# Start-up of the first feed-forward block: weight fetch order, transpose banks and the timing of the first RMS norm

A Trainium2 kernel in Tile, reviewed for correctness before it was run.

## The reference

~~~python
import jax
import jax.numpy as jnp
from jax import lax
import numpy as np
D_MODEL = 1024
BATCH = 1
SEQ = 256
DEPTH = 2
HEAD_DIM = 64
D_FF = 2816
RMS_EPS = 1e-6
Q_BLOCK = 128
NEG_INF = -1e30
LRU_WIDTH = 768
LRU_BLOCKS = 6
LRU_BLOCK_W = LRU_WIDTH // LRU_BLOCKS
CONV_WIDTH = 4
LRU_C = 8.0
NSA_HEADS = 12
NSA_KV_HEADS = 3
NSA_GROUP = NSA_HEADS // NSA_KV_HEADS
NSA_Q_W = NSA_HEADS * HEAD_DIM
NSA_KV_W = NSA_KV_HEADS * HEAD_DIM
CMP_BLOCK = 32
CMP_STRIDE = 16
CMP_HIDDEN = 256
SEL_BLOCK = 64
SEL_TOPN = 16
WIN = 512
FORCE_SCORE = 1e9
DIL_GROUPS = ((128, 1), (512, 4), (2048, 16))
DIL_HEADS_PER_GROUP = 4
DIL_HEADS = DIL_HEADS_PER_GROUP * len(DIL_GROUPS)
DIL_W = DIL_HEADS * HEAD_DIM
DIL_OUT_W = DIL_HEADS_PER_GROUP * HEAD_DIM
DIL_PAD = max(w for w, _ in DIL_GROUPS)
IN_SPLITS = (LRU_WIDTH, LRU_WIDTH,
             NSA_Q_W,
             NSA_KV_W, NSA_KV_W,
             NSA_KV_W, NSA_KV_W,
             NSA_KV_W, NSA_KV_W,
             NSA_HEADS * 3,
             DIL_W, DIL_W, DIL_W,
             D_MODEL, D_MODEL, D_MODEL)
IN_WIDTH = sum(IN_SPLITS)
IN_OFFSETS = tuple(int(o) for o in np.cumsum(IN_SPLITS)[:-1])
kernel_name = 'hybrid_rglru_nsa_dilated_macaron'
def rms_norm(x, g):
    xf = x.astype(jnp.float32)
    y = xf * lax.rsqrt(jnp.mean(xf * xf, axis=-1, keepdims=True) + RMS_EPS)
    return (y * g.astype(jnp.float32)).astype(x.dtype)
def swiglu(x, w1, w3, w2):
    return (jax.nn.silu(x @ w1) * (x @ w3)) @ w2
def masked_softmax(s, mask):
    s = jnp.where(mask, s, NEG_INF)
    m = jnp.max(s, axis=-1, keepdims=True)
    e = jnp.where(mask, jnp.exp(s - m), 0.0)
    den = jnp.maximum(jnp.sum(e, axis=-1, keepdims=True), 1e-30)
    return e / den, m + jnp.log(den)
def causal_conv(x, w, b):
    S_ = x.shape[1]
    xp = jnp.pad(x, ((0, 0), (CONV_WIDTH - 1, 0), (0, 0)))
    out = b
    for j in range(CONV_WIDTH):
        out = out + w[j] * xp[:, j:j + S_]
    return out
def rg_lru(x, w_a, b_a, w_i, b_i, lam):
    B_, S_, _ = x.shape
    xf = x.astype(jnp.float32)
    xb = xf.reshape(B_, S_, LRU_BLOCKS, LRU_BLOCK_W)
    r = jax.nn.sigmoid(jnp.einsum('bshi,hij->bshj', xb, w_a.astype(jnp.float32)).reshape(B_, S_, LRU_WIDTH) + b_a)
    i = jax.nn.sigmoid(jnp.einsum('bshi,hij->bshj', xb, w_i.astype(jnp.float32)).reshape(B_, S_, LRU_WIDTH) + b_i)
    log_a = -LRU_C * r * jax.nn.softplus(-lam.astype(jnp.float32))
    a = jnp.exp(log_a)
    u = jnp.sqrt(-jnp.expm1(2.0 * log_a)) * (i * xf)
    def combine(c1, c2):
        a1, b1 = c1
        a2, b2 = c2
        return a1 * a2, a2 * b1 + b2
    _, h = lax.associative_scan(combine, (a, u), axis=1)
    return h.astype(x.dtype)
def nsa_attention(q, k_cmp, v_cmp, k_slc, v_slc, k_win, v_win, gate_logits,
                  cmp_pos_k, cmp_pos_v, cmp_k_w1, cmp_k_w2, cmp_v_w1, cmp_v_w2):
    B_, S_ = q.shape[0], q.shape[1]
    scale = HEAD_DIM ** -0.5
    q = q.reshape(B_, S_, NSA_KV_HEADS, NSA_GROUP, HEAD_DIM)
    gates = jax.nn.sigmoid(gate_logits.astype(jnp.float32)).reshape(B_, S_, NSA_KV_HEADS, NSA_GROUP, 3)
    def to_heads(t):
        return t.reshape(B_, S_, NSA_KV_HEADS, HEAD_DIM)
    n_cmp = (S_ - CMP_BLOCK) // CMP_STRIDE + 1
    cmp_idx = np.arange(n_cmp)[:, None] * CMP_STRIDE + np.arange(CMP_BLOCK)[None, :]
    def compress(kv, pos, w1, w2):
        blocks = to_heads(kv)[:, cmp_idx] + pos[None, None, :, None, :]
        blocks = jnp.transpose(blocks, (0, 1, 3, 2, 4)).reshape(B_, n_cmp, NSA_KV_HEADS, CMP_BLOCK * HEAD_DIM)
        return jax.nn.gelu(blocks @ w1) @ w2
    kc = compress(k_cmp, cmp_pos_k, cmp_k_w1, cmp_k_w2)
    vc = compress(v_cmp, cmp_pos_v, cmp_v_w1, cmp_v_w2)
    cmp_end = jnp.asarray(np.arange(n_cmp) * CMP_STRIDE + CMP_BLOCK - 1, jnp.int32)
    n_sel = S_ // SEL_BLOCK
    n_top = min(SEL_TOPN, n_sel)
    sel_of_cmp = jax.nn.one_hot(jnp.asarray(np.arange(n_cmp) * CMP_STRIDE // SEL_BLOCK, jnp.int32),
                                n_sel, dtype=jnp.float32)
    sel_blk = jnp.arange(n_sel, dtype=jnp.int32)
    ks_t = jnp.transpose(to_heads(k_slc), (0, 2, 1, 3))
    vs_t = jnp.transpose(to_heads(v_slc), (0, 2, 1, 3))
    gather_rows = jax.vmap(jax.vmap(lambda src, idx: src[idx]))
    kw_p = jnp.pad(to_heads(k_win), ((0, 0), (WIN, 0), (0, 0), (0, 0)))
    vw_p = jnp.pad(to_heads(v_win), ((0, 0), (WIN, 0), (0, 0), (0, 0)))
    def block(qb):
        start = qb * Q_BLOCK
        t = start + jnp.arange(Q_BLOCK, dtype=jnp.int32)
        qq = lax.dynamic_slice_in_dim(q, start, Q_BLOCK, axis=1)
        gg = lax.dynamic_slice_in_dim(gates, start, Q_BLOCK, axis=1)
        s_c = jnp.einsum('bqkgd,bckd->bkgqc', qq, kc).astype(jnp.float32) * scale
        p_c, _ = masked_softmax(s_c, cmp_end[None, :] <= t[:, None])
        o_c = jnp.einsum('bkgqc,bckd->bqkgd', p_c.astype(vc.dtype), vc)
        imp = jnp.einsum('bkgqc,cn->bkqn', p_c, sel_of_cmp)
        cur = (t // SEL_BLOCK)[:, None]
        imp = jnp.where((sel_blk[None, :] == cur) | (sel_blk[None, :] == 0), FORCE_SCORE,
                        jnp.where(sel_blk[None, :] > cur, -1.0, imp))
        _, top = lax.top_k(imp, n_top)
        n_keys = n_top * SEL_BLOCK
        kpos = (top[..., None] * SEL_BLOCK + jnp.arange(SEL_BLOCK, dtype=jnp.int32)).reshape(
            B_, NSA_KV_HEADS, Q_BLOCK * n_keys)
        k_sel = gather_rows(ks_t, kpos).reshape(B_, NSA_KV_HEADS, Q_BLOCK, n_keys, HEAD_DIM)
        v_sel = gather_rows(vs_t, kpos).reshape(B_, NSA_KV_HEADS, Q_BLOCK, n_keys, HEAD_DIM)
        kpos = kpos.reshape(B_, NSA_KV_HEADS, 1, Q_BLOCK, n_keys)
        s_s = jnp.einsum('bqkgd,bkqnd->bkgqn', qq, k_sel).astype(jnp.float32) * scale
        p_s, _ = masked_softmax(s_s, kpos <= t[:, None])
        o_s = jnp.einsum('bkgqn,bkqnd->bqkgd', p_s.astype(v_sel.dtype), v_sel)
        k_w = lax.dynamic_slice_in_dim(kw_p, start, WIN + Q_BLOCK, axis=1)
        v_w = lax.dynamic_slice_in_dim(vw_p, start, WIN + Q_BLOCK, axis=1)
        wpos = start - WIN + jnp.arange(WIN + Q_BLOCK, dtype=jnp.int32)
        dist = t[:, None] - wpos[None, :]
        s_w = jnp.einsum('bqkgd,bskd->bkgqs', qq, k_w).astype(jnp.float32) * scale
        p_w, _ = masked_softmax(s_w, (dist >= 0) & (dist < WIN) & (wpos[None, :] >= 0))
        o_w = jnp.einsum('bkgqs,bskd->bqkgd', p_w.astype(v_w.dtype), v_w)
        o = gg[..., 0:1] * o_c + gg[..., 1:2] * o_s + gg[..., 2:3] * o_w
        return o.reshape(B_, Q_BLOCK, NSA_Q_W).astype(q.dtype)
    out = lax.map(block, jnp.arange(S_ // Q_BLOCK, dtype=jnp.int32))
    return jnp.transpose(out, (1, 0, 2, 3)).reshape(B_, S_, NSA_Q_W)
def dilated_attention(q, k, v):
    B_, S_ = q.shape[0], q.shape[1]
    scale = HEAD_DIM ** -0.5
    n_grp = len(DIL_GROUPS)
    shp = (B_, S_, n_grp, DIL_HEADS_PER_GROUP, HEAD_DIM)
    q = q.reshape(shp)
    pad = ((0, 0), (DIL_PAD, 0), (0, 0), (0, 0), (0, 0))
    k_p = jnp.pad(k.reshape(shp), pad)
    v_p = jnp.pad(v.reshape(shp), pad)
    def block(qb):
        start = qb * Q_BLOCK
        t = start + jnp.arange(Q_BLOCK, dtype=jnp.int32)
        qq = lax.dynamic_slice_in_dim(q, start, Q_BLOCK, axis=1)
        outs, lses = [], []
        for gi, (window, dil) in enumerate(DIL_GROUPS):
            n_keys = window // dil + 1
            kpos = t[:, None] - dil * jnp.arange(n_keys, dtype=jnp.int32)[None, :]
            idx = (kpos + DIL_PAD).reshape(-1)
            kg = jnp.take(k_p[:, :, gi], idx, axis=1).reshape(B_, Q_BLOCK, n_keys, DIL_HEADS_PER_GROUP, HEAD_DIM)
            vg = jnp.take(v_p[:, :, gi], idx, axis=1).reshape(B_, Q_BLOCK, n_keys, DIL_HEADS_PER_GROUP, HEAD_DIM)
            s = jnp.einsum('bqhd,bqnhd->bhqn', qq[:, :, gi], kg).astype(jnp.float32) * scale
            p, lse = masked_softmax(s, kpos >= 0)
            outs.append(jnp.einsum('bhqn,bqnhd->bqhd', p.astype(vg.dtype), vg))
            lses.append(jnp.transpose(lse[..., 0], (0, 2, 1)))
        wts = jax.nn.softmax(jnp.stack(lses, axis=-1), axis=-1)
        o = jnp.sum(jnp.stack(outs, axis=-1) * wts[:, :, :, None, :], axis=-1)
        return o.reshape(B_, Q_BLOCK, DIL_OUT_W).astype(q.dtype)
    out = lax.map(block, jnp.arange(S_ // Q_BLOCK, dtype=jnp.int32))
    return jnp.transpose(out, (1, 0, 2, 3)).reshape(B_, S_, DIL_OUT_W)
def hybrid_mixer(h, w_in, conv_w, conv_b, lru_wa, lru_ba, lru_wi, lru_bi, lru_lambda,
                 cmp_pos_k, cmp_pos_v, cmp_k_w1, cmp_k_w2, cmp_v_w1, cmp_v_w2,
                 w_up_a, w_up_b, w_up_c, w_out):
    (a_x, a_gate, b_q, b_kc, b_vc, b_ks, b_vs, b_kw, b_vw, b_gate,
     c_q, c_k, c_v, m_a, m_b, m_c) = jnp.split(h @ w_in, list(IN_OFFSETS), axis=-1)
    y_a = rg_lru(causal_conv(a_x, conv_w, conv_b), lru_wa, lru_ba, lru_wi, lru_bi, lru_lambda)
    y_a = (y_a * jax.nn.gelu(a_gate)) @ w_up_a
    y_b = nsa_attention(b_q, b_kc, b_vc, b_ks, b_vs, b_kw, b_vw, b_gate,
                        cmp_pos_k, cmp_pos_v, cmp_k_w1, cmp_k_w2, cmp_v_w1, cmp_v_w2) @ w_up_b
    y_c = dilated_attention(c_q, c_k, c_v) @ w_up_c
    merged = jax.nn.sigmoid(m_a) * y_a + jax.nn.sigmoid(m_b) * y_b + jax.nn.sigmoid(m_c) * y_c
    return merged @ w_out
def _normal(key, shape, scale):
    return jax.random.normal(key, shape, jnp.float32) * scale
def setup_inputs(seed: int = 0) -> dict:
    key = jax.random.key(seed)
    k = jax.random.split(key, 32)
    L = DEPTH
    a_lo, a_hi = 0.9 ** (1.0 / LRU_C), 0.999 ** (1.0 / LRU_C)
    a0 = jax.random.uniform(k[13], (L, LRU_WIDTH), jnp.float32, a_lo, a_hi)
    flat = CMP_BLOCK * HEAD_DIM
    return {
        'x': _normal(k[0], (BATCH, SEQ, D_MODEL), 1.0),
        'ffn1_norm': 1.0 + _normal(k[1], (L, D_MODEL), 0.01),
        'ffn1_w1': _normal(k[2], (L, D_MODEL, D_FF), D_MODEL ** -0.5),
        'ffn1_w3': _normal(k[3], (L, D_MODEL, D_FF), D_MODEL ** -0.5),
        'ffn1_w2': _normal(k[4], (L, D_FF, D_MODEL), D_FF ** -0.5),
        'mix_norm': 1.0 + _normal(k[5], (L, D_MODEL), 0.01),
        'w_in': _normal(k[6], (L, D_MODEL, IN_WIDTH), D_MODEL ** -0.5),
        'conv_w': _normal(k[7], (L, CONV_WIDTH, LRU_WIDTH), CONV_WIDTH ** -0.5),
        'conv_b': _normal(k[8], (L, LRU_WIDTH), 0.01),
        'lru_wa': _normal(k[9], (L, LRU_BLOCKS, LRU_BLOCK_W, LRU_BLOCK_W), LRU_BLOCK_W ** -0.5),
        'lru_ba': _normal(k[10], (L, LRU_WIDTH), 0.01),
        'lru_wi': _normal(k[11], (L, LRU_BLOCKS, LRU_BLOCK_W, LRU_BLOCK_W), LRU_BLOCK_W ** -0.5),
        'lru_bi': _normal(k[12], (L, LRU_WIDTH), 0.01),
        'lru_lambda': jnp.log(a0) - jnp.log1p(-a0),
        'cmp_pos_k': _normal(k[14], (L, CMP_BLOCK, HEAD_DIM), 0.1),
        'cmp_pos_v': _normal(k[15], (L, CMP_BLOCK, HEAD_DIM), 0.1),
        'cmp_k_w1': _normal(k[16], (L, flat, CMP_HIDDEN), flat ** -0.5),
        'cmp_k_w2': _normal(k[17], (L, CMP_HIDDEN, HEAD_DIM), CMP_HIDDEN ** -0.5),
        'cmp_v_w1': _normal(k[18], (L, flat, CMP_HIDDEN), flat ** -0.5),
        'cmp_v_w2': _normal(k[19], (L, CMP_HIDDEN, HEAD_DIM), CMP_HIDDEN ** -0.5),
        'w_up_a': _normal(k[20], (L, LRU_WIDTH, D_MODEL), LRU_WIDTH ** -0.5),
        'w_up_b': _normal(k[21], (L, NSA_Q_W, D_MODEL), NSA_Q_W ** -0.5),
        'w_up_c': _normal(k[22], (L, DIL_OUT_W, D_MODEL), DIL_OUT_W ** -0.5),
        'w_out': _normal(k[23], (L, D_MODEL, D_MODEL), D_MODEL ** -0.5),
        'ffn2_norm': 1.0 + _normal(k[24], (L, D_MODEL), 0.01),
        'ffn2_w1': _normal(k[25], (L, D_MODEL, D_FF), D_MODEL ** -0.5),
        'ffn2_w3': _normal(k[26], (L, D_MODEL, D_FF), D_MODEL ** -0.5),
        'ffn2_w2': _normal(k[27], (L, D_FF, D_MODEL), D_FF ** -0.5),
        'final_norm': 1.0 + _normal(k[28], (D_MODEL,), 0.01),
    }
def reference(x, ffn1_norm, ffn1_w1, ffn1_w3, ffn1_w2, mix_norm, w_in, conv_w, conv_b,
              lru_wa, lru_ba, lru_wi, lru_bi, lru_lambda, cmp_pos_k, cmp_pos_v,
              cmp_k_w1, cmp_k_w2, cmp_v_w1, cmp_v_w2, w_up_a, w_up_b, w_up_c, w_out,
              ffn2_norm, ffn2_w1, ffn2_w3, ffn2_w2, final_norm):
    for l in range(DEPTH):
        x = x + 0.5 * swiglu(rms_norm(x, ffn1_norm[l]), ffn1_w1[l], ffn1_w3[l], ffn1_w2[l])
        x = x + hybrid_mixer(rms_norm(x, mix_norm[l]), w_in[l], conv_w[l], conv_b[l],
                             lru_wa[l], lru_ba[l], lru_wi[l], lru_bi[l], lru_lambda[l],
                             cmp_pos_k[l], cmp_pos_v[l], cmp_k_w1[l], cmp_k_w2[l],
                             cmp_v_w1[l], cmp_v_w2[l], w_up_a[l], w_up_b[l], w_up_c[l], w_out[l])
        x = x + 0.5 * swiglu(rms_norm(x, ffn2_norm[l]), ffn2_w1[l], ffn2_w3[l], ffn2_w2[l])
    return rms_norm(x, final_norm)
_drawn_inputs = setup_inputs
def setup_inputs(seed=0):
    import zlib
    import numpy as np
    out = dict(_drawn_inputs(seed))
    spreads = {}
    factors = {'ffn1_norm': 8.0,
     'mix_norm': 8.0,
     'conv_b': 8.07,
     'lru_ba': 31.514,
     'lru_bi': 27.687,
     'cmp_pos_k': 8.0,
     'ffn2_norm': 59.818,
     'final_norm': 165.864,
     'cmp_pos_v': 30.785}
    for name, (base, spread) in spreads.items():
        noise = np.random.default_rng([zlib.crc32(name.encode()), seed]).standard_normal(out[name].shape)
        drawn = base * np.exp(spread * noise) if base else spread * noise
        out[name] = jnp.asarray(drawn.astype(out[name].dtype))
    for name, factor in factors.items():
        out[name] = (out[name] * factor).astype(out[name].dtype)
    return out
~~~

## The kernel before

This version passed the check below.

Parts that the change does not touch are left out, as marked.

~~~python
from collections import deque
from contextlib import ExitStack
from functools import partial
import numpy as np
import concourse.bass as bass
import concourse.tile as tile
from concourse import bacc, mybir
from concourse._compat import with_exitstack
F32 = mybir.dt.float32
F32R = mybir.dt.float32r
BF16 = mybir.dt.bfloat16
AF = mybir.ActivationFunctionType
OP = mybir.AluOpType
AX = mybir.AxisListType
D = 1024
S = 256
L = 2
FF = 2816
EPS = 1e-6
SCALE = 0.125
BIG = -1e30
DELAY = 3
UPS = (("a", 0), ("a", 1), ("b", 0), ("c", 0), ("b", 1), ("c", 1))
SHARE = {"a": 0.0, "k": 1.3, "q": 1.1, "v": 1.1, "d": 1.5, "m": 1.4, "u": 1.2}
LOOK = 2
GELU_C = 0.7978845608028654
GELU_S = 0.044715 ** 0.5
HEADS = (0, 4, 1, 5, 2, 6, 3, 7, 8, 9, 10, 11)
# ... lines 29 to 33 left out
CHUNKS = {
# ... lines 35 to 43 left out
BY_CHANNEL = {n for n in CHUNKS if n[0] in "akq" or n in ("d0", "d1", "d2", "d3", "d4", "d5")}
WIDTH = {n: len(c) for n, c in CHUNKS.items()}
W_IN_OFF = {}
# ... lines 47 to 50 left out
C_ID = 0
C_MASK = 128
C_CADD = C_MASK + 4 * 256
C_C01 = C_CADD + 30
C_BLK = C_C01 + 30
C_END = C_BLK + 4
# ... lines 57 to 77 left out
def lay_out(inp):
# ... lines 79 to 90 left out
    for n, cols in CHUNKS.items():
        k = 4 if n in BY_CHANNEL else 2
        w = inp["w_in"][:, :, list(cols)].reshape(L, 8 // k, k, 128, WIDTH[n]).transpose(0, 1, 3, 2, 4)
        parts.append(w.reshape(L, -1))
    a["w_in"] = np.concatenate(parts, axis=1)
    for n in "abc":
# ... lines 97 to 120 left out
def trunk(ctx, tc, T, out, depth=L):
    nc = tc.nc
    V, A, PE, G = nc.vector, nc.scalar, nc.tensor, nc.gpsimd
    cpool = ctx.enter_context(tc.tile_pool(name="consts", bufs=1))
    wpool = ctx.enter_context(tc.tile_pool(name="weights", bufs=4))
    big = ctx.enter_context(tc.tile_pool(name="big", bufs=14))
    work = ctx.enter_context(tc.tile_pool(name="work", bufs=2))
    accp = ctx.enter_context(tc.tile_pool(name="acc", bufs=3, space=bass.MemoryType.PSUM))
    stp = ctx.enter_context(tc.tile_pool(name="st", bufs=4, space=bass.MemoryType.PSUM))
    op_ = ctx.enter_context(tc.tile_pool(name="o", bufs=1, space=bass.MemoryType.PSUM))
    def acc():
        t = accp.tile([128, 512], F32, name="acc", tag="acc")
        return t
    def st(*shape):
        t = stp.tile([128] + list(shape), F32, name="st", tag="st")
        return t
    def slot(*shape, dt=F32):
        t = big.tile([128] + list(shape), dt, name="b", tag="b")
        return t
    x = cpool.tile([128, 2, D], F32, name="x")
    cst = cpool.tile([128, C_END], F32, name="cst")
    ident = cst[:, C_ID:C_ID + 128]
    A.dma_start(cst[:, :C_MASK], T["consts"][:, :C_MASK])
    def resident(n, shape, q=G):
        t = cpool.tile([128] + shape, F32, name=n)
# ... lines 146 to 153 left out
    def resident_later(n, shape):
        t = cpool.tile([128] + shape, F32, name=n)
        later.append((t, T[n]))
        return t
    for n in ("mix_norm", "ffn2_norm"):
# ... lines 159 to 164 left out
    pos = {n: resident_later("cmp_pos_" + n, [L, 16]) for n in "kv"}
    later.append((cst[:, C_MASK:], T["consts"][:, C_MASK:]))
    def load_later():
        for dst, src in later:
# ... lines 169 to 172 left out
    eps = cpool.tile([128, 1], F32, name="eps")
    V.memset(eps, EPS)
    root = cpool.tile([128, 2], F32, name="root")
    A.copy(root[:, 0:1], eps)
    idle = work.tile([128, 512], BF16, name="junk", bufs=1)
    V.memset(idle, 0.0)
    warm = op_.tile([128, 512], F32, name="o", tag="o")
    def keep_warm(n):
        for _ in range(n):
            PE.matmul(warm, idle[:, :128], idle, start=True, stop=True)
    keep_warm(6)
    xhl = cpool.tile([128, 8, 2, S], F32R, name="xhl")
    xh, xl = xhl[:, :, 0], xhl[:, :, 1]
    ss = cpool.tile([128, 2, 2], F32, name="ss")
    expo = cpool.tile([128, 2], F32, name="expo")
    V.memset(expo, -0.5)
    rr = cpool.tile([128, 2], F32, name="rr")
    rh = cpool.tile([128, 2], F32, name="rh")
    R = cpool.tile([128, S], F32, name="R")
    w2k = cpool.tile([128, 2, 2, 64], F32, name="w2k")
    w2v = cpool.tile([128, 2, 64], F32, name="w2v")
    pc = cpool.tile([128, 2, 12, 32], F32, name="pc")
    G.memset(pc, 0.0)
    kc = cpool.tile([128, 2, 2, 15], F32, name="kc")
    G.memset(kc, 0.0)
    def split(src, hi, lo, scale=None):
        if scale is None:
            a = A.copy(hi, src)
            v = V.tensor_tensor(lo, src, hi.bitcast(F32), OP.subtract)
        else:
            a = A.activation(hi, src, AF.Copy, scale=scale)
            v = V.scalar_tensor_tensor(lo, src, scale, hi.bitcast(F32), op0=OP.mult, op1=OP.subtract)
        return a, v
    def softplus():
        t0, t1 = [work.tile([128, L, 6], F32, name=n) for n in ("t0", "t1")]
        V.tensor_scalar(t0, lam, -1.0, None, op0=OP.mult)
        V.tensor_tensor(t1, t0, lam, OP.max)
        A.activation(t1, t1, AF.Exp, scale=-1.0)
        V.tensor_scalar(sp2, t1, 2.0, None, op0=OP.add)
        V.reciprocal(sp2, sp2)
        V.tensor_tensor(t1, t1, sp2, OP.mult)
        V.tensor_tensor(sp2, t1, t1, OP.mult)
        V.tensor_scalar(sp4, sp2, 1.0 / 19.0, None, op0=OP.mult)
        for d in (17, 15, 13, 11, 9, 7, 5, 3):
            V.scalar_tensor_tensor(sp4, sp4, 1.0 / d, sp2, op0=OP.add, op1=OP.mult)
        V.scalar_tensor_tensor(sp4, sp4, 1.0, t1, op0=OP.add, op1=OP.mult)
        V.tensor_scalar(t0, t0, 0.0, None, op0=OP.max)
        V.scalar_tensor_tensor(t0, sp4, 2.0, t0, op0=OP.mult, op1=OP.add)
        V.tensor_scalar(sp2, t0, 2.0, None, op0=OP.mult)
        V.tensor_scalar(sp4, t0, -4.0, None, op0=OP.mult)
        V.tensor_scalar(hba, ba, 0.5, None, op0=OP.mult)
        V.tensor_scalar(hbi, bi, 0.5, None, op0=OP.mult)
    beside = deque()
    waiting = []
    credit = [0.0]
    def tick(c):
        credit[0] = min(credit[0] + c, 4.0)
        while beside and credit[0] > 0:
            c = next(beside[0], None)
            if c is None:
                beside.popleft()
            else:
                credit[0] -= c
    def drain(g):
        while g in beside:
            tick(1.0)
    def after(n, f):
        waiting.append([n, f])
    def settle():
        for w in list(waiting):
            w[0] -= 1
            if w[0] <= 0:
                waiting.remove(w)
                w[1]()
    def order(names, first=2):
        names = list(names)
        return [(c, q) for q in range(2) for c in names[:first]] + [(c, q) for c in names[first:] for q in range(2)]
    def stream():
        for l in range(depth):
            for f in (1, 2):
                for c, q in order(range(22), 3 if l == 0 and f == 1 else 2):
                    yield T[f"w13_{f}"][l, c, q]
                for c in range(2):
                    for q in range(11):
                        yield T[f"w2_{f}"][l, c, q]
                if f == 2:
                    continue
                for n, q in order(n for n in CHUNKS if n[0] == "a") + [
                        (n, q) for n in CHUNKS if n[0] != "a" for q in range(2 if n in BY_CHANNEL else 4)]:
                    w = 1024 if n in BY_CHANNEL else 2 * WIDTH[n]
                    o = W_IN_OFF[n] + q * 128 * w
                    yield T["w_in"][l, o:o + 128 * w].rearrange("(p c) -> p c", p=128)
                for n, c in UPS:
                    for q in range(T["up_" + n].shape[2]):
                        yield T["up_" + n][l, c, q]
                for q0 in (0, 2):
                    for c in range(2):
                        for q in (q0, q0 + 1):
                            yield T["w_out"][l, q, c]
    pieces = stream()
    ahead = deque()
    casts = []
    def load(parts=1, between=None):
        nxt = next(pieces, None)
        if nxt is None:
            return None
        n = nxt.shape[1]
        raw = wpool.tile([128, 1024], F32, name="raw", tag="raw", bufs=3)
        step = n // parts
        for c in range(0, n, step):
            if c:
                between()
            nc.sync.dma_start(raw[:, c:c + step], nxt[:, c:c + step])
        return raw, n
    def halve(raw, n, parts=1):
        wh = wpool.tile([128, 1024], F32R, name="wh", tag="wh")
        wl = wpool.tile([128, 1024], F32R, name="wl", tag="wl")
        ahead.append((wh, wl, n))
        step = n // parts
        def part(c):
            casts[:] = [split(raw[:, c:c + step], wh[:, c:c + step], wl[:, c:c + step])]
        return [partial(part, c) for c in range(0, n, step)]
    def fetch():
        piece = load()
        if piece is not None:
            for part in halve(*piece):
                part()
    def weights(n):
        while len(ahead) <= (LOOK if not k_first else 0):
            before = len(ahead)
            fetch()
            if len(ahead) == before:
                break
        wh, wl, w = ahead.popleft()
        assert w == n
        return wh, wl
    def by_row(lhs, accs, n, first, last):
        wh, wl = weights(2 * n)
        for t in range(2):
            for k in range(2):
                h, l = wh[:, k * n:(k + 1) * n], wl[:, k * n:(k + 1) * n]
                ah, al = [a[:, 128 * t:128 * t + 128] for a in lhs(k)]
                PE.matmul(accs[t][:, :n], ah, h, start=first and k == 0, stop=False)
                PE.matmul(accs[t][:, :n], ah, l, start=False, stop=False)
                PE.matmul(accs[t][:, :n], al, h, start=False, stop=last and k == 1)
        settle()
    k_first = [True] * 3
    early = {}
    def by_channel(half, a):
        wh, wl = weights(1024)
        steps = [(m, k) for m in range(2) for k in range(4)]
        if k_first:
            k_first.pop()
            steps = [(m, k) for k in range(4) for m in range(2)]
        for m, k in steps:
            c = slice(256 * k + 128 * m, 256 * k + 128 * m + 128)
            first, last = half == 0 and k == 0, half == 1 and k == 3
            PE.matmul(a[m], wh[:, c], xhl[:, 4 * half + k], start=first, stop=False, skip_group_check=True)
            p = PE.matmul(a[m][:, 0:S], wl[:, c], xh[:, 4 * half + k], start=False, stop=last, skip_group_check=True)
            if early and (len(k_first), m, k) in early:
                early.pop((len(k_first), m, k))(p)
        settle()
    def packed(half, a):
        wh, wl = weights(1024)
        for m in range(2):
            o = a[:, S * m:S * m + S]
            for k in range(4):
                c = slice(256 * k + 128 * m, 256 * k + 128 * m + 128)
                first, last = half == 0 and k == 0 and m == 0, half == 1 and k == 3 and m == 1
                PE.matmul(o, wh[:, c], xh[:, 4 * half + k], start=first, stop=False, skip_group_check=True)
                PE.matmul(o, wh[:, c], xl[:, 4 * half + k], start=False, stop=False, skip_group_check=True)
                PE.matmul(o, wl[:, c], xh[:, 4 * half + k], start=False, stop=last, skip_group_check=True)
        settle()
    def halves(a):
        return a.rearrange("p (b c) -> p b c", b=2)
    def channels(steps, use, share=0.0):
        accs = {}
        for c, q in steps:
            if isinstance(c, int):
                if q == 0:
                    accs[c] = acc(), st(512)
                by_channel(q, accs[c])
                if q == 1:
                    a = accs.pop(c)
                    sums = work.tile([128, 2, S], F32, name="sums")
                    for m in range(2):
                        A.copy(sums[:, m], a[m][:, S:])
                        V.tensor_tensor(sums[:, m], a[m][:, 0:S], sums[:, m], OP.add)
                    use(c, sums)
            else:
                if q == 0:
                    accs[c] = acc()
                packed(q, accs[c])
                if q == 1:
                    use(c, halves(accs.pop(c)))
            tick(share)
    def from_x(g):
        return lambda k: (xh[:, 2 * g + k, :], xl[:, 2 * g + k, :])
    def turn(ps, blocks):
        for b, bl in enumerate(blocks):
            for t in range(2):
                r = PE.transpose(ps[:, b, t, :], bl[t], ident)
        return r
    def turn_x(g, half):
        for j in (2 * half, 2 * half + 1):
            ps = st(2, 2, 128)
            turn(ps, [[x[:, t, 128 * k:128 * k + 128] for t in range(2)] for k in (2 * j, 2 * j + 1)])
            for b in range(2):
                k = 2 * j + b
                split(ps[:, b].rearrange("p t c -> p (t c)"), xh[:, k, :], xl[:, k, :], g[:, k:k + 1])
    def turn_one(g, k, warm_up=0):
        ps = st(2, 128)
        for t in range(2):
            last = PE.transpose(ps[:, t], x[:, t, 128 * k:128 * k + 128], ident)
        if warm_up:
            with tc.issue_after(last.ins):
                keep_warm(warm_up)
        return split(ps.rearrange("p t c -> p (t c)"), xh[:, k, :], xl[:, k, :], g[:, k:k + 1])
    def square_sum(t, c):
        junk = work.tile([128, 512], BF16, name="junk", bufs=1)
        A.activation(junk, x[:, t, 512 * c:512 * c + 512], AF.Square, accum_out=ss[:, t, c:c + 1])
    last_rms = []
    def inv_rms():
        ms = work.tile([128, 2], F32, name="ms")
        G.tensor_tensor(ms, ss[:, :, 0], ss[:, :, 1], OP.add)
        G.tensor_scalar(ms, ms, 1.0 / D, EPS, op0=OP.mult, op1=OP.add)
        G.tensor_tensor(rr, ms, expo, OP.pow)
        last_rms[:] = [G.tensor_scalar(rh, rr, 0.5, None, op0=OP.mult)]
    def spread_rms():
        ps = st(S)
        for t in range(2):
            PE.matmul(ps[:, 128 * t:128 * t + 128], rr[:, t:t + 1].to_broadcast([128, 128]), ident,
                      start=True, stop=True)
        A.copy(R, ps)
    def norm_start(g):
        if not early:
            after(1, lambda: turn_x(g, 1))
        def squares():
            with tc.issue_after(casts[0][0].ins):
                for t in range(2):
                    square_sum(t, 1)
        after(2, squares)
        after(2, inv_rms)
        after(3, spread_rms)
    def ffn(f, l, g, g_next, last_silu=None):
        norm_start(g)
        gh = [slot(6, S, dt=F32R) for _ in range(4)]
        gl = [slot(6, S, dt=F32R) for _ in range(4)]
        def gated(c, sums):
            V.tensor_tensor(sums[:, 0], sums[:, 0], R, OP.mult)
            A.activation(sums[:, 0], sums[:, 0], AF.Silu)
            V.tensor_tensor(sums[:, 1], sums[:, 1], sums[:, 0], OP.mult)
            i, j = divmod(c, 6)
            split(sums[:, 1], gh[i][:, j], gl[i][:, j])
            if c == 21 and last_silu is not None:
                last_silu(sums[:, 0])
        channels(order(range(22), 3 if l == 0 and f == 1 else 2), gated)
        def from_g(q):
            def lhs(k):
                i, j = divmod(2 * q + k, 6)
                return gh[i][:, j, :], gl[i][:, j, :]
            return lhs
        for c in range(2):
            accs = [acc(), acc()]
            for q in range(11):
                by_row(from_g(q), accs, 512, q == 0, q == 10)
            for t in range(2):
                xs = x[:, t, 512 * c:512 * c + 512]
                V.scalar_tensor_tensor(xs, accs[t], rh[:, t:t + 1], xs, op0=OP.mult, op1=OP.add)
            if c == 0 and g_next is not None:
                after(DELAY, lambda: turn_x(g_next, 0))
            if c == 0 or g_next is None:
                after(4 - 4 * c, lambda c=c: [square_sum(t, c) for t in range(2)])
        if g_next is None:
            settle()
    def mixer(l, g_mix, g_next):
        norm_start(g_mix)
        lru_w = slot(2, 6, 128)
        cws, sums_c = [], []
        def load_cw(h):
            cws.append({})
            for n in "kv":
                for q in range(4 * h, 4 * h + 4):
                    if n == "k":
                        w = work.tile([128, 2, 256], F32, name="cw1", bufs=4)
                    else:
                        w = work.tile([128, 2, 256], F32, name="cw2", tag="p", bufs=4)
                    cws[h][n, q] = w
                    G.dma_start(w.rearrange("p a b -> p (a b)"), T[f"cmp_{n}_w1"][l, q])
        def load_small():
            with tc.issue_after(last_rms[0].ins):
                G.dma_start(lru_w[:, 0], T["lru_wa"][l])
                G.dma_start(lru_w[:, 1], T["lru_wi"][l])
                for s in range(2):
                    G.dma_start(w2k[:, :, s, :], T["cmp_k_w2"][:, l])
                G.dma_start(w2v, T["cmp_v_w2"][:, l])
                load_cw(0)
        after(4, load_small)
        def rows(n):
            accs = [acc(), acc()]
            for q in range(4):
                by_row(from_x(q), accs, WIDTH[n], q == 0, q == 3)
                tick(SHARE[n[0]] * WIDTH[n] / 512)
            return accs
        def normed(dst, src, p=slice(0, 128)):
            V.tensor_tensor(dst, src, R[p, None, :].to_broadcast([p.stop - p.start, src.shape[1], S]), OP.mult)
        def plain(k, *numbers):
            return [(f"{k}{i}", q) for i in numbers for q in range(2)]
        def scaled(dst, src, t, on_v):
            if on_v:
                V.tensor_scalar(dst, src, rr[:, t:t + 1], None, op0=OP.mult)
            else:
                A.activation(dst, src, AF.Copy, scale=rr[:, t:t + 1])
        ax = slot(6, 259)
        ag = slot(6, S)
        G.memset(ax[:, :, 0:3], 0.0)
        def take_a(n, sums):
            k = 2 * int(n[1])
            normed(ax[:, k:k + 2, 3:] if k < 6 else ag[:, k - 6:k - 4, :], sums)
        channels(order(n for n in CHUNKS if n[0] == "a"), take_a)
        ya_parts = []
        def three(a, i):
            return a[:, i:i + 3].rearrange("p a b -> p (a b)")
        def lru(between):
            xc, th, u, s = slot(6, S), slot(6, S), slot(6, S), slot(6, S)
            for i in range(6):
# ... lines 499 to 503 left out
                yield 1.2
                ps = st(2, S)
                for k in range(2):
                    PE.matmul(ps[:, k], lru_w[:, k, i, :], xc[:, i], start=True, stop=True)
                A.activation(th[:, i], ps[:, 0], AF.Tanh, bias=hba[:, l, i:i + 1], scale=0.5)
                A.activation(u[:, i], ps[:, 1], AF.Tanh, bias=hbi[:, l, i:i + 1], scale=0.5)
# ... lines 510 to 534 left out
        def products(h):
            if h == 0:
                sums_c.append(st(256))
            for q in range(4 * h, 4 * h + 4):
                for j in range(2):
# ... lines 540 to 546 left out
        g_lru = lru(half_way)
        beside.append(g_lru)
        kvT, kT = slot(6, S), slot(3, S)
        def take_k(n, sums):
            for m in range(2):
                i = 2 * int(n[1]) + m
                if i < 3:
                    for par in range(2):
# ... lines 555 to 557 left out
                        G.dma_start(kvT[o, k, :], kvT[p, k, :])
                else:
                    normed(kT[:, i - 3:i - 2], sums[:, m:m + 1])
        channels(plain("k", 0, 1), take_k, SHARE["k"])
        M = slot(2, 16, 48)
# ... lines 563 to 575 left out
        def compress():
# ... lines 577 to 579 left out
            z = work.tile([128, 256], F32, name="z", tag="sums")
            p2 = [st(2, 45), st(2, 45)]
            for i in range(2):
                p = slice(64 * i, 64 * i + 45)
# ... lines 584 to 592 left out
            hk = work.tile([128, 2, 45], F32, name="hk", bufs=1)
# ... lines 594 to 600 left out
            yield 1.0
            ps = st(45)
            for m in range(2):
                PE.matmul(ps, w2k[:, m].rearrange("p s d -> p (s d)"), hk[:, m, :], start=m == 0, stop=m == 1)
            for par in range(2):
                p = slice(64 * par, 64 * par + 64)
                A.copy(kc[p, 0, par], ps[p, 15 * par:15 * par + 15])
                A.copy(kc[p, 1, par], ps[p, 30:45])
            ps = st(2, 64)
            for y in range(2):
                for m in range(2):
# ... lines 612 to 617 left out
        g_cmp = compress()
        beside.append(g_cmp)
        def cross(dst, src):
            G.dma_start(dst, src)
# ... lines 622 to 640 left out
        gates = work.tile([128, 2, 36], F32, name="gates")
# ... lines 642 to 646 left out
        def turn_p(p0, p1, on_v):
            ps = st(3, 128)
            PE.transpose(ps[:, 0], p0, ident)
            PE.transpose(ps[:, 1], p1[:, 0:128], ident)
            PE.transpose(ps[:, 2], p1[:, 128:256], ident)
            pt = work.tile([128, 384], F32, name="pt", bufs=8)
            if on_v:
                V.tensor_copy(pt, ps.rearrange("p a b -> p (a b)"))
            else:
                A.copy(pt, ps.rearrange("p a b -> p (a b)"))
            return pt
        def values(o, v, cols, pts, first, last):
            for k in range(2):
                for par in range(2):
                    PE.matmul(o[64 * par:64 * par + 64, 128 * k:256], v[:, k, cols[par]:cols[par] + 64],
                              pts[par][:, 256 * k:256 * k + 256 - 128 * k], start=first and k == 0,
                              stop=last and k == 1, skip_group_check=True)
        yb_parts = []
        def sparse():
            sh = [128, 2, 12, 15]
            ps = st(2, 12, 16)
            for i in range(6):
                for t in range(2):
                    PE.matmul(ps[:, t, 2 * i:2 * i + 2, 0:15], qT[:, i, 128 * t:128 * t + 128],
                              kc[:, i // 4], start=True, stop=True)
            e = work.tile(sh, F32, name="ce", tag="sums")
            add = cst[:, C_CADD:C_CADD + 30].rearrange("p (t c) -> p t c", t=2)[:, :, None, :].to_broadcast(sh)
            one = cst[:, C_C01:C_C01 + 30].rearrange("p (t c) -> p t c", t=2)[:, :, None, :].to_broadcast(sh)
            V.tensor_tensor(e, ps[:, :, :, 0:15], add, OP.add)
            m = work.tile([128, 2, 12], F32, name="cm")
# ... lines 677 to 687 left out
            pct = work.tile([128, 3, S], F32, name="pct", bufs=1)
            for y in range(3):
                ps = st(2, 128)
                for t in range(2):
                    PE.transpose(ps[:, t], pc[:, t, 4 * y:4 * y + 4, :].rearrange("p g c -> p (g c)"), ident)
# ... lines 693 to 695 left out
            def scores(i):
                prob = []
                for par in range(2):
                    mx = work.tile([128, 2, 2], F32, name="mx", bufs=4)
                    den = work.tile([128, 2, 2], F32, name="den", bufs=4)
                    pp = work.tile([128, 2, 384], F32, name="p", tag="p", bufs=4)
                    p = [pp[:, :, 0:128], pp[:, :, 128:384]]
                    for t in range(2):
                        w = 128 * (t + 1)
                        ps = st(2, w)
                        q = (qa, qb)[par][:, i, 128 * t:128 * t + 128]
                        for k in (kh, kl):
                            ks = k[:, par:4:2, 0:w] if i < 4 else k[:, 4:6, 0:w]
                            PE.matmul(ps, q, ks, start=k is kh, stop=k is kl)
                        for b in range(2):
                            V.tensor_tensor_reduce(p[t][:, b], ps[:, b], mask(0, t), -SCALE, 3e38, OP.add, OP.min,
                                                   mx[:, t, b:b + 1])
                    for t in range(2):
                        for b in range(2):
                            A.activation(p[t][:, b], p[t][:, b], AF.Exp, bias=mx[:, t, b:b + 1], scale=-1.0,
                                         accum_out=den[:, t, b:b + 1])
                    prob.append((p, den))
                return prob
            def weigh(i, prob):
# ... lines 720 to 730 left out
            for i in range(6):
                weigh(i, prob)
                nxt = scores(i + 1) if i < 5 else None
                yield 4.2
                e = i % 2
# ... lines 736 to 743 left out
                o = op_.tile([128, 2, S], F32, name="o", tag="o")
                for e in range(2):
                    n = i - 1 + e
                    PE.matmul(o[:, e], vc[:, n // 4, 2 * (n % 2):2 * (n % 2) + 2, :].rearrange("p g d -> p (g d)"),
                              pct[:, n // 2], start=e == 0, stop=False, skip_group_check=True)
                for e in range(2):
                    for b in range(2):
                        cols = [192 * b + 64 * (par if i < 4 else 2) for par in range(2)]
                        values(o[:, e], vT, cols, [pts[e, b, 0], pts[e, b, 1]], False, e == 1 and b == 1)
                split(o.rearrange("p e s -> p (e s)"), *[y[:, i - 1:i + 1, :].rearrange("p e s -> p (e s)") for y in yb_parts])
                yield 0.8
        g_nsa = sparse()
        beside.append(g_nsa)
        dq, dk = slot(6, S), slot(6, S)
        def take_d(n, sums):
            k = 2 * int(n[1])
            normed(dq[:, k:k + 2, :] if k < 6 else dk[:, k - 6:k - 4, :], sums)
        channels(plain("d", 0, 1, 2, 3, 4, 5), take_d, SHARE["d"])
        dv = slot(2, 768)
# ... lines 763 to 767 left out
        def dilated():
            yc_parts.append(slot(2, 2, S, dt=F32R))
            yc = yc_parts[0]
            units = [(jp, g) for jp in range(2) for g in range(3)]
            mx = [work.tile([128, 2, 2, 3], F32, name="dmx") for _ in range(2)]
            den = [work.tile([128, 2, 2, 3], F32, name="dden") for _ in range(2)]
            p = {}
            def scores(pair):
                ps = {}
                for jp, g in pair:
                    i = 2 * g + jp
                    for par in range(2):
                        ps[jp, g, par] = st(384)
                    for t in range(2):
                        for par in range(2):
                            half = slice(64 * par, 64 * par + 64)
                            PE.matmul(ps[jp, g, par][:, 128 * t:128 * t + 128 * (t + 1)],
                                      dq[half, i, 128 * t:128 * t + 128], dk[half, i, 0:128 * (t + 1)],
                                      start=True, stop=True)
                for jp, g in pair:
                    pp = work.tile([128, 2, 384], F32, name="p", tag="p", bufs=4)
# ... lines 789 to 796 left out
            def merge(jp):
                m = work.tile([128, 2, 2], F32, name="dm")
# ... lines 799 to 813 left out
            def weighted(jp, pts):
                o = op_.tile([128, S], F32, name="o", tag="o")
# ... lines 816 to 830 left out
            yield 0.4
            merge(1)
            yield 2.4
            pts = turned(1)
            yield 0.6
            weighted(1, pts)
            yield 0.4
        g_dil = dilated()
        beside.append(g_dil)
        mg = {(c, t): slot(3, 512) for c in range(2) for t in range(2)}
        for c in range(2):
            for b in range(3):
                accs = rows(f"m{c}{b}")
                for t in range(2):
                    A.activation(mg[c, t][:, b, :], accs[t], AF.Tanh, scale=rh[:, t:t + 1])
        def up(b, c):
            ng = (3, 3, 1)[b]
            if b < 2:
                parts = (ya_parts, yb_parts)[b]
            else:
                parts = [yc_parts[0][:, 0], yc_parts[0][:, 1]]
            accs = [acc(), acc()]
            for q in range(ng):
                by_row(lambda k: (parts[0][:, 2 * q + k, :], parts[1][:, 2 * q + k, :]),
                       accs, 512, q == 0, q == ng - 1)
                tick(SHARE["u"])
            for t in range(2):
                g = mg[c, t]
                V.scalar_tensor_tensor(g[:, b], g[:, b], 1.0, accs[t], op0=OP.add, op1=OP.mult)
                if b:
                    V.tensor_tensor(g[:, 0], g[:, 0], g[:, b], OP.add)
        drain(g_lru)
        up(0, 0)
        up(0, 1)
        drain(g_nsa)
        up(1, 0)
        drain(g_dil)
        up(2, 0)
        merged = [slot(4, S, dt=F32R) for _ in range(4)]
        def turn_m(c):
            for j in range(2):
                ps = st(2, 2, 128)
                turn(ps, [[mg[c, t][:, 0, 128 * k:128 * k + 128] for t in range(2)] for k in (2 * j, 2 * j + 1)])
                split(ps.rearrange("p b t c -> p (b t c)"),
                      merged[2 * c][:, 2 * j:2 * j + 2, :].rearrange("p b c -> p (b c)"),
                      merged[2 * c + 1][:, 2 * j:2 * j + 2, :].rearrange("p b c -> p (b c)"), 0.5)
        after(DELAY, lambda: turn_m(0))
        up(1, 1)
        up(2, 1)
        after(2, lambda: turn_m(1))
        def from_m(q):
            def lhs(k):
                c, j = divmod(2 * q + k, 4)
                return merged[2 * c][:, j, :], merged[2 * c + 1][:, j, :]
            return lhs
        fourth = op_.tile([128, 512], F32, name="o", tag="o")
        accs = [[acc(), acc()], [acc(), fourth]]
        for q0 in (0, 2):
            for c in range(2):
                for q in (q0, q0 + 1):
                    by_row(from_m(q), accs[c], 512, q == 0, q == 3)
                if q0 == 0:
                    continue
                for t in range(2):
                    xs = x[:, t, 512 * c:512 * c + 512]
                    V.tensor_tensor(xs, accs[c][t], xs, OP.add)
                if c == 0:
                    after(1, lambda: turn_x(g_next, 0))
                    after(3, lambda: [square_sum(t, 0) for t in range(2)])
    sp2, sp4, hba, hbi = [cpool.tile([128, L, 6], F32, name=n) for n in ("sp2", "sp4", "hba", "hbi")]
    def first_squares():
        with tc.issue_after(casts[0][0].ins):
            for t in range(2):
                square_sum(t, 0)
    after(2, first_squares)
    after(8, load_later)
    def later_softplus():
        with tc.issue_after(casts[0][1].ins):
            softplus()
    after(12, later_softplus)
    gf = []
    def prepare(a):
        gf.append(slot(D))
        G.dma_start(gf[0], T["final_norm"].to_broadcast([128, D]))
        A.activation(root[:, 0:1], a[:, 0:1], AF.Sqrt, bias=eps, scale=0.0)
    g0 = gn["ffn1_norm"][:, 0, :]
    first = [load(2, lambda: load_x(256, 512)), load(), load()]
    load_x(512, 1024)
    parts = [f for i, piece in enumerate(first) for f in halve(*piece, 2 - min(i, 1))]
    def next_part(ready):
        with tc.issue_after(ready[0].ins), tc.issue_after(ready[1].ins):
            parts.pop(0)()
    def turn_after(product, k):
        with tc.issue_after(product.ins):
            return turn_one(g0, k)
    made = [turn_one(g0, 0), turn_one(g0, 1, 4)]
    next_part(made[0])
    next_part(made[1])
    def second(product):
        turn_after(product, 2)
        made = turn_after(product, 3)
        next_part(made)
        next_part(made)
    early[2, 1, 0] = second
    for k in range(4):
        early[0, 1, k] = partial(turn_after, k=4 + k)
    for l in range(depth):
        g1, gm, g2 = [gn[n][:, l, :] for n in ("ffn1_norm", "mix_norm", "ffn2_norm")]
        ffn(1, l, g1, gm)
        mixer(l, gm, g2)
        if l + 1 < depth:
            ffn(2, l, g2, gn["ffn1_norm"][:, l + 1, :])
        else:
            ffn(2, l, g2, None, prepare)
    dst = out.rearrange("(t p) d -> p t d", p=128)
    for t in range(2):
        V.tensor_tensor(root[:, t:t + 1], ss[:, t, 0:1], ss[:, t, 1:2], OP.add)
        A.activation(root[:, t:t + 1], root[:, t:t + 1], AF.Sqrt, bias=eps, scale=1.0 / D)
        V.reciprocal(root[:, t:t + 1], root[:, t:t + 1])
        for c in range(2):
            s = slice(512 * c, 512 * c + 512)
            V.scalar_tensor_tensor(x[:, t, s], x[:, t, s], root[:, t:t + 1], gf[0][:, s], op0=OP.mult, op1=OP.mult)
            (nc.sync if c else A).dma_start(dst[:, t, s], x[:, t, s])
def build(arrays, depth=L):
    nc = bacc.Bacc("TRN2", target_bir_lowering=False, num_devices=1)
    T = {n: nc.dram_tensor(n, v.shape, mybir.dt.from_np(v.dtype), kind="ExternalInput").ap()
         for n, v in arrays.items()}
    out = nc.dram_tensor("out_0_dram", (S, D), F32, kind="ExternalOutput").ap()
    with tile.TileContext(nc) as tc:
        trunk(tc, T, out, depth)
    return nc
def kernel(**inputs):
    from concourse.bass_utils import run_bass_kernel_spmd
    arrays = lay_out({k: np.asarray(v) for k, v in inputs.items()})
    nc = build(arrays)
    names = list(arrays)
    r = run_bass_kernel_spmd(nc, [{n: arrays[n] for n in names}], core_ids=[0])
    return r.results[0]["out_0_dram"].reshape(1, S, D)
~~~

## The change

The change reshapes the opening of the first feed-forward block so that the tensor engine waits less. The first half-1 product also walks its contraction blocks in the outer loop, and its weight piece is fetched alone, with its casts queued behind the split of transposed block 4. Blocks 5 and 7 are transposed into the otherwise idle `o` bank, so that consecutive transposes do not queue for the one free `st` slot. The first square sums, the inverse RMS and its spread move to the end of the fourth product, where the first consumer still finds `R` ready.

~~~diff
--- before.py
+++ after.py
@@ -271,8 +271,9 @@
                             yield T["w_out"][l, q, c]
     pieces = stream()
     ahead = deque()
     casts = []
+    hold = []
     def load(parts=1, between=None):
         nxt = next(pieces, None)
         if nxt is None:
             return None
@@ -295,9 +296,14 @@
     def fetch():
         piece = load()
         if piece is not None:
             for part in halve(*piece):
-                part()
+                if hold:
+                    made = hold.pop()
+                    with tc.issue_after(made[0].ins), tc.issue_after(made[1].ins):
+                        part()
+                else:
+                    part()
     def weights(n):
         while len(ahead) <= (LOOK if not k_first else 0):
             before = len(ahead)
             fetch()
@@ -315,9 +321,9 @@
                 PE.matmul(accs[t][:, :n], ah, h, start=first and k == 0, stop=False)
                 PE.matmul(accs[t][:, :n], ah, l, start=False, stop=False)
                 PE.matmul(accs[t][:, :n], al, h, start=False, stop=last and k == 1)
         settle()
-    k_first = [True] * 3
+    k_first = [True] * 4
     early = {}
     def by_channel(half, a):
         wh, wl = weights(1024)
         steps = [(m, k) for m in range(2) for k in range(4)]
@@ -380,9 +386,9 @@
             for b in range(2):
                 k = 2 * j + b
                 split(ps[:, b].rearrange("p t c -> p (t c)"), xh[:, k, :], xl[:, k, :], g[:, k:k + 1])
     def turn_one(g, k, warm_up=0):
-        ps = st(2, 128)
+        ps = op_.tile([128, 2, 128], F32, name="o", tag="o") if k in (5, 7) else st(2, 128)
         for t in range(2):
             last = PE.transpose(ps[:, t], x[:, t, 128 * k:128 * k + 128], ident)
         if warm_up:
             with tc.issue_after(last.ins):
@@ -410,11 +416,12 @@
         def squares():
             with tc.issue_after(casts[0][0].ins):
                 for t in range(2):
                     square_sum(t, 1)
-        after(2, squares)
-        after(2, inv_rms)
-        after(3, spread_rms)
+        late = 2 * bool(early)
+        after(2 + late, squares)
+        after(2 + late, inv_rms)
+        after(3 + late // 2, spread_rms)
     def ffn(f, l, g, g_next, last_silu=None):
         norm_start(g)
         gh = [slot(6, S, dt=F32R) for _ in range(4)]
         gl = [slot(6, S, dt=F32R) for _ in range(4)]
@@ -901,9 +908,9 @@
     def first_squares():
         with tc.issue_after(casts[0][0].ins):
             for t in range(2):
                 square_sum(t, 0)
-    after(2, first_squares)
+    after(4, first_squares)
     after(8, load_later)
     def later_softplus():
         with tc.issue_after(casts[0][1].ins):
             softplus()
@@ -930,11 +937,15 @@
         turn_after(product, 2)
         made = turn_after(product, 3)
         next_part(made)
         next_part(made)
-    early[2, 1, 0] = second
+    def third(product, k):
+        made = turn_after(product, k)
+        if k == 4:
+            hold.append(made)
+    early[3, 1, 0] = second
     for k in range(4):
-        early[0, 1, k] = partial(turn_after, k=4 + k)
+        early[1, 1, k] = partial(third, k=4 + k)
     for l in range(depth):
         g1, gm, g2 = [gn[n][:, l, :] for n in ("ffn1_norm", "mix_norm", "ffn2_norm")]
         ffn(1, l, g1, gm)
         mixer(l, gm, g2)
~~~

## The check

The check is the build for the chip, then a run in the instruction-level simulator with its race detector on. The run must end, and the outputs must be finite and agree with the reference within bounds. The ways it can end:

A. it passes
B. a data race: two accesses to the same memory (SBUF, PSUM or DRAM) that nothing orders, a PSUM bank conflict among them
C. a semaphore race: a wait that different increments can meet, or an increment or clear that is not ordered with a wait and can change what the wait sees
D. deadlock or hang: instructions wait on each other for ever, whether the build finds the cycle, the simulator stops, or the run times out
E. NaN or inf turns up in an output or on the way
F. wrong values: finite, but they differ from the reference by more than the check allows
G. a read of memory that was never written or still holds another tile's data, or an access out of bounds
H. the build refuses the kernel: no space, an operand or instruction that the hardware rules do not allow, or a check of the builder such as low-precision accumulation
I. the chip stops the program with an error

## The review, before the run

**Counter and hook keys.** `k_first = [True] * 4` is popped before the key is tested, so calls 1 to 4 see lengths 3, 2, 1 and 0. With `first=3` the calls are (0,0), (1,0), (2,0), (0,1). `early[3, 1, 0]` fires in call 1 and `early[1, 1, k]` in call 3, the same calls as before. Blocks 4 to 7 are therefore traced before call 4 reads `xhl[:, 4 + k]`. All five hooks are consumed and `early` is empty in call 4.

**Weight queue.** `ahead` starts with three pieces, and the four parts are used by two direct `next_part` calls and two in `second`. Calls 1 to 3 drain it to zero. In call 4 `k_first` still has one entry, so the threshold is 0 and exactly one piece is fetched and popped. Call 5 has an empty `k_first` and fetches three. `wh` and `wl` have four slots: pieces 0 to 3 fill them, and pieces 4 to 6 need pieces 0 to 2, which finished products release. `raw` has three slots, and each reuse waits only for earlier casts.

**The hold edge.** `third` appends only for `k == 4`, and call 4's `fetch` pops it. `made` is the `(a, v)` pair from `split`, one ScalarE and one VectorE instruction, as in `next_part`. The new casts wait for block 4's splits. Those need piece 2, `x` and an `st` slot, and nothing from piece 3, so there is no cycle.

**`o` bank, one slot (least trusted place).** The order of tiles is `warm`, block 5, block 7, then in each layer the attention tiles and `fourth`. Every shown write of `warm` comes from `keep_warm(6)` or `turn_one(g0, 1, 4)`, both traced before block 5. Block 7 waits for block 5's two splits, which depend on nothing later. A further `keep_warm` in an omitted part, after block 5, would deadlock the slot; nothing shown suggests one. `[128, 2, 128]` F32 is 1 KiB and fits the bank. Both halves are written by transposes before they are read. The VectorE read in `split` also needs `hi` from ScalarE, so the two readers are ordered.

**Stale written-bits in `o`.** The later attention tile in `sparse` begins with `start=e == 0` over all 128 partitions, which clears the bank. The second half then overwrites. What blocks 5 and 7 leave there is harmless.

**`st` bank, four slots.** Three are held by the open accumulators. Blocks 4 and 6 share the fourth, then `spread_rms` takes it. The next accumulator's `st` follows the release of accumulator 0. Fewer transposes compete for that slot than before.

**Norm timing.** `early` is non-empty when `norm_start` runs for the first block, so `late` is 2 and `squares`, `inv_rms` and `spread_rms` all get count 4. `first_squares` also gets 4 and was registered earlier. The fourth `settle()` therefore runs column 0 squares, column 1 squares, inverse, spread, in that order. That settle sits inside `by_channel`, ahead of `use(c, sums)`, so `R` is written before `gated(0)` reads it. A count of 5 would have read `R` unwritten; 4 is the last safe value. Later norms get `late` 0 and keep their counts.

**Accumulation.** Call 4 with `k` outside interleaves `a[0]` and `a[1]`, which are in different banks. `first` is false for half 1, and `last` falls on `k == 3` for each. Each bank sees the same products in the same order, so numerics do not change.

**Other.** `casts[0][0]` at the fourth settle is piece 3's ScalarE cast, so the squares' edge points backward. `junk` has one slot, and its earlier user `idle` ends with the warm-up matmuls. SBUF and PSUM totals are unchanged, and there are no new DMAs or hand-written semaphores.

Chances: A 93%, B 1%, C 0.5%, D 3%, E 0.3%, F 0.7%, G 0.6%, H 0.7%, I 0.2%.

Forecast: A.

## The result

The version passed the check. It also gave the right result on a Trainium2 chip.

## An earlier try

An earlier version of this change read memory that it had not written, or went out of bounds:

~~~text
RuntimeError: Attempt to read data for sbuf tensor R_110 (id: 26) accessed memory that's uninitialized
~~~

From that version to this one:

~~~diff
--- before.py
+++ after.py
@@ -266,18 +266,19 @@
                     for q in range(T["up_" + n].shape[2]):
                         yield T["up_" + n][l, c, q]
                 for q0 in (0, 2):
                     for c in range(2):
                         for q in (q0, q0 + 1):
                             yield T["w_out"][l, q, c]
     pieces = stream()
     ahead = deque()
     casts = []
+    hold = []
     def load(parts=1, between=None):
         nxt = next(pieces, None)
         if nxt is None:
             return None
         n = nxt.shape[1]
         raw = wpool.tile([128, 1024], F32, name="raw", tag="raw", bufs=3)
         step = n // parts
         for c in range(0, n, step):
             if c:
@@ -290,19 +291,24 @@
         ahead.append((wh, wl, n))
         step = n // parts
         def part(c):
             casts[:] = [split(raw[:, c:c + step], wh[:, c:c + step], wl[:, c:c + step])]
         return [partial(part, c) for c in range(0, n, step)]
     def fetch():
         piece = load()
         if piece is not None:
             for part in halve(*piece):
-                part()
+                if hold:
+                    made = hold.pop()
+                    with tc.issue_after(made[0].ins), tc.issue_after(made[1].ins):
+                        part()
+                else:
+                    part()
     def weights(n):
         while len(ahead) <= (LOOK if not k_first else 0):
             before = len(ahead)
             fetch()
             if len(ahead) == before:
                 break
         wh, wl, w = ahead.popleft()
         assert w == n
         return wh, wl
@@ -310,19 +316,19 @@
         wh, wl = weights(2 * n)
         for t in range(2):
             for k in range(2):
                 h, l = wh[:, k * n:(k + 1) * n], wl[:, k * n:(k + 1) * n]
                 ah, al = [a[:, 128 * t:128 * t + 128] for a in lhs(k)]
                 PE.matmul(accs[t][:, :n], ah, h, start=first and k == 0, stop=False)
                 PE.matmul(accs[t][:, :n], ah, l, start=False, stop=False)
                 PE.matmul(accs[t][:, :n], al, h, start=False, stop=last and k == 1)
         settle()
-    k_first = [True] * 3
+    k_first = [True] * 4
     early = {}
     def by_channel(half, a):
         wh, wl = weights(1024)
         steps = [(m, k) for m in range(2) for k in range(4)]
         if k_first:
             k_first.pop()
             steps = [(m, k) for k in range(4) for m in range(2)]
         for m, k in steps:
             c = slice(256 * k + 128 * m, 256 * k + 128 * m + 128)
@@ -408,19 +414,19 @@
         if not early:
             after(1, lambda: turn_x(g, 1))
         def squares():
             with tc.issue_after(casts[0][0].ins):
                 for t in range(2):
                     square_sum(t, 1)
         late = 2 * bool(early)
         after(2 + late, squares)
         after(2 + late, inv_rms)
-        after(3 + late, spread_rms)
+        after(3 + late // 2, spread_rms)
     def ffn(f, l, g, g_next, last_silu=None):
         norm_start(g)
         gh = [slot(6, S, dt=F32R) for _ in range(4)]
         gl = [slot(6, S, dt=F32R) for _ in range(4)]
         def gated(c, sums):
             V.tensor_tensor(sums[:, 0], sums[:, 0], R, OP.mult)
             A.activation(sums[:, 0], sums[:, 0], AF.Silu)
             V.tensor_tensor(sums[:, 1], sums[:, 1], sums[:, 0], OP.mult)
             i, j = divmod(c, 6)
@@ -926,21 +932,25 @@
             return turn_one(g0, k)
     made = [turn_one(g0, 0), turn_one(g0, 1, 4)]
     next_part(made[0])
     next_part(made[1])
     def second(product):
         turn_after(product, 2)
         made = turn_after(product, 3)
         next_part(made)
         next_part(made)
-    early[2, 1, 0] = second
+    def third(product, k):
+        made = turn_after(product, k)
+        if k == 4:
+            hold.append(made)
+    early[3, 1, 0] = second
     for k in range(4):
-        early[0, 1, k] = partial(turn_after, k=4 + k)
+        early[1, 1, k] = partial(third, k=4 + k)
     for l in range(depth):
         g1, gm, g2 = [gn[n][:, l, :] for n in ("ffn1_norm", "mix_norm", "ffn2_norm")]
         ffn(1, l, g1, gm)
         mixer(l, gm, g2)
         if l + 1 < depth:
             ffn(2, l, g2, gn["ffn1_norm"][:, l + 1, :])
         else:
             ffn(2, l, g2, None, prepare)
     dst = out.rearrange("(t p) d -> p t d", p=128)
~~~

## Which parts matter

Each of these was run through the same check:

- the change without its part at lines 299 to 299 (from `part()`) of the kernel before: passed the check
- the change without its part at lines 319 to 319 (from `k_first = [True] * 3`) of the kernel before: was refused by the build ("  line 976, in kernel: nc = build(arrays) /   line 970, in build: with tile.TileContext(nc) as tc:")

## Why

The version passed the check and gave the right result on a Trainium2 chip. Four places carry the risk.

**When `R` is written.** Each `by_channel` call ends with `settle()`, and `channels` runs `use(c, sums)` only after that call returns. With `first=3` the first calls are (0,0), (1,0), (2,0), (0,1), so `gated(0)` runs after the fourth `settle()`. It reads `R` in `V.tensor_tensor(sums[:, 0], sums[:, 0], R, OP.mult)`. `early` still holds hooks when `norm_start` runs, so `late` is 2. `after(3 + late // 2, spread_rms)` then gives a count of 4, and the write of `R` is traced just before its first reader.

The earlier try had `3 + late`, which is 5. Its spread ran inside the fifth call, one call after `gated(0)`, and the run stopped with "Attempt to read data for sbuf tensor R_110 (id: 26) accessed memory that's uninitialized". Tracked dependencies order a read against writes traced before it; they cannot supply a write that is traced later.

At count 4, `settle` walks the list in registration order: `first_squares`, `squares`, `inv_rms`, `spread_rms`. Both columns of `ss` are therefore written before `inv_rms` reads them.

**Counter and hook keys.** The key is `(len(k_first), m, k)` after the pop. With `k_first = [True] * 4`, calls 1 to 4 see 3, 2, 1, 0, so `early[3, 1, 0]` fires in call 1 and `early[1, 1, k]` in call 3. `second` produces blocks 2 and 3 and the casts of pieces 1 and 2. Its hook comes at k equal to 0, before call 1 reaches blocks 2 and 3.

With the list left at three entries, the lengths seen are 2, 1, 0. No call sees 3, so `second` never runs, and calls 2 and 3 read `wh` and `wl` tiles that nothing writes. That version was refused by the build at `with tile.TileContext(nc) as tc:`. The printed text gives no cause; the unwritten weight tiles are the likely one, by reading.

**The `hold` edge.** It puts piece 3's casts behind the two splits of block 4. Those splits are traced in call 3 and need piece 2's product, `x` and a PSUM slot, nothing of piece 3. With `fetch` back at a plain `part()`, the kernel also passed. The edge is thus not needed for correctness: the data dependencies already order the casts against the products.

**The `o` slot.** In code order `warm` comes first, with its last shown write in `turn_one(g0, 1, 4)`, then blocks 5 and 7, then in each layer the attention tiles and `fourth`. Block 7 waits for block 5's splits, which stand earlier and need nothing later. Within a split, VectorE reads `hi`, which ScalarE writes, so the two engines do not read the bank at once. Later accumulation in `sparse` opens with `start=e == 0`, so bits left by the transposes do not matter.

**Not settled.** No run left out the `o` tiles, the move of `first_squares` to 4, or the hook lines by themselves. No timing is shown, so whether the start became faster is open.

## On a chip

A simulator pass does not by itself show how written-bits left in the `o` bank by transposes behave on silicon; the Trainium skill's PSUM page says these bits persist and that a starting matmul clears them for its bank and quadrants, which the shown `start` flags rely on. Here the chip run gave the right result. Speed on the chip is shown by nothing printed above.

## The review in hindsight

The forecast was right, and the step that decided it was the count of `settle()` calls: "A count of 5 would have read `R` unwritten; 4 is the last safe value." The earlier try used exactly 5 and stopped on `R`. The walk through the counter lengths 3, 2, 1, 0 was the other load-bearing step; the run with three entries was refused by the build.

The trust ranking was less good. The `o` bank was called the least trusted place, while the shown failures came from the norm's count and from the counter that keys the hooks.

One claim was too strong: that a further `keep_warm` after block 5 "would deadlock the slot". Such a matmul needs only `idle` and `warm`, so the scheduler may place it ahead of block 5's first write. A cycle would need an edge tying it behind block 5 or something later, as `tc.issue_after` could. This was not run.

## What to carry to other kernels

When callbacks are released by a counter, count the calls up to the first reader and check that the producer runs no later than that call, before the consumer is traced; one count too many here read `R` before it was written. When hooks are keyed by a counter's remaining length, change the counter and every key together, because a key that no call reaches silently drops the work behind it. An extra issue-order edge should be checked for cycles, but need not be what makes the data correct: the kernel passed without the `hold` edge.
